# A change to a kernel

A Trainium2 kernel in Tile. Each change is traced through the code before it is run; then its result is given, and at the end why.

## The inputs

From the reference program:

~~~python
D_MODEL = 1024
BATCH = 1
SEQ = 256
DEPTH = 2
N_MIXERS = 2
N_HEADS = 16
HEAD_DIM = D_MODEL // N_HEADS
MOBA_BLOCK = 256
MOBA_TOPK = 3
Q_CHUNK = 32
ROPE_THETA = 10000.0
CONV_WIDTH = 3
D_FF = 2816
RMS_EPS = 1e-6
NEG_INF = -1e30
N_CONV_LAYERS = (DEPTH + 1) // 2
N_ATTN_LAYERS = DEPTH // 2
kernel_name = "hybrid_shortconv_moba_convffn"
_drawn_inputs = setup_inputs
def setup_inputs(seed: int = 0) -> dict:
    key = jax.random.key(seed)
    ks = jax.random.split(key, 16)
    D = D_MODEL
    f32 = jnp.float32
    def nrm(k, shape, scale):
        return jax.random.normal(k, shape, dtype=f32) * scale
    return {
        "x": nrm(ks[0], (BATCH, SEQ, D), 1.0),
        "mix_norm": 1.0 + nrm(ks[1], (DEPTH, D), 0.02),
        "sc_w_in": nrm(ks[2], (N_CONV_LAYERS, D, 3 * D), D ** -0.5),
        "sc_w_conv": nrm(ks[3], (N_CONV_LAYERS, CONV_WIDTH, D), CONV_WIDTH ** -0.5),
        "sc_w_out": nrm(ks[4], (N_CONV_LAYERS, D, D), D ** -0.5),
        "moba_w_qkv": nrm(ks[5], (N_ATTN_LAYERS, D, 3 * D), D ** -0.5),
        "moba_w_o": nrm(ks[6], (N_ATTN_LAYERS, D, D), D ** -0.5),
        "ffn_norm": 1.0 + nrm(ks[7], (DEPTH, D), 0.02),
        "ffn_w_up": nrm(ks[8], (DEPTH, D, 2 * D_FF), D ** -0.5),
        "ffn_w_conv": nrm(ks[9], (DEPTH, CONV_WIDTH, 2 * D_FF), CONV_WIDTH ** -0.5),
        "ffn_w_down": nrm(ks[10], (DEPTH, D_FF, D), D_FF ** -0.5),
        "final_norm": 1.0 + nrm(ks[11], (D,), 0.02),
    }
def setup_inputs(seed=0):
    import zlib
    import numpy as np
    out = dict(_drawn_inputs(seed))
    spreads = {}
    factors = {'ffn_norm': 3.469, 'final_norm': 2.827}
    for name, (base, spread) in spreads.items():
        noise = np.random.default_rng([zlib.crc32(name.encode()), seed]).standard_normal(out[name].shape)
        drawn = base * np.exp(spread * noise) if base else spread * noise
        out[name] = __import__('jax').numpy.asarray(drawn.astype(out[name].dtype))
    for name, factor in factors.items():
        out[name] = (out[name] * factor).astype(out[name].dtype)
    return out
~~~

## The kernel

This version passes the check below.

~~~python
from contextlib import ExitStack
import numpy as np
import concourse.bass as bass
import concourse.tile as tile
from concourse import mybir
from concourse._compat import with_exitstack
F32 = mybir.dt.float32
F32R = mybir.dt.float32r
AF = mybir.ActivationFunctionType
ALU = mybir.AluOpType
P = 128
D = 1024
T = 256
DFF = 2816
NH = 16
HD = 64
ND = D // P
NF = DFF // P
EPS = 1e-6
NEG = -1e30
U = 1024
U0 = 3 * 2 * P
LAG_MIX = 3
LAG_FFN = 4
NG = 5
LOADS = 4
SPLITS = 6
NBIG = 14
NT = 10
NPS = 7
WARM = 13
def weight_plan():
    plan = [("first", q) for q in range(4)]
    for j in range(ND):
        if j:
            plan += [("in", 0, 1, j), ("in", 0, 2, j), ("in", 0, 0, j)]
        if j >= LAG_MIX:
            plan.append(("out", 0, j - LAG_MIX))
    plan += [("out", 0, j) for j in range(ND - LAG_MIX, ND)]
    for layer in range(2):
        if layer == 1:
            plan += [("v", h, c) for h in range(2) for c in range(4)]
            for p in range(ND):
                plan += [("q", p), ("k", p)]
            plan += [("o", p) for p in range(ND)]
        for j in range(NF):
            plan += [("up", layer, 0, j), ("up", layer, 1, j)]
            if j >= LAG_FFN:
                plan.append(("down", layer, j - LAG_FFN))
        plan += [("down", layer, j) for j in range(NF - LAG_FFN, NF)]
    return plan
PLAN = weight_plan()
INDEX = {k: i for i, k in enumerate(PLAN)}
NU = len(PLAN)
WIDTH = [U0 if k[0] == "first" else U for k in PLAN]
CHUNKS = [[0], [1], [2], [3], [4]]
while CHUNKS[-1][-1] + 1 < NU:
    _s = CHUNKS[-1][-1] + 1
    CHUNKS.append(list(range(_s, min(_s + 2, NU))))
CHUNK_OF = {u: (c, sum(WIDTH[v] for v in us if v < u)) for c, us in enumerate(CHUNKS) for u in us}
CHUNK_WIDTH = [sum(WIDTH[u] for u in us) for us in CHUNKS]
CHUNK_START = [P * sum(CHUNK_WIDTH[:c]) for c in range(len(CHUNKS))]
class InOrder:
    def __init__(self, tc, engine):
        self.tc, self.engine, self.last = tc, engine, None
    def __getattr__(self, name):
        f = getattr(self.engine, name)
        def call(*args, **kw):
            r = f(*args, **kw)
            if self.last is not None:
                self.tc.add_manual_dep(
                    r.ins,
                    self.last.name,
                    mybir.DependencyInfo(
                        mybir.DependencyClass.NoSync, mybir.DependencyReason.DATA
                    ),
                    reason="issue order",
                )
            self.last = r.ins
            return r
        return call
@with_exitstack
def trunk(ctx: ExitStack, tc: tile.TileContext, x, wall, gains, small, ropes, masks, out):
    nc = tc.nc
    V, S, G, E = (InOrder(tc, e) for e in (nc.vector, nc.scalar, nc.gpsimd, nc.tensor))
    cp = ctx.enter_context(tc.tile_pool(name="cp", bufs=1))
    wp = ctx.enter_context(tc.tile_pool(name="wp", bufs=LOADS))
    ap_ = ctx.enter_context(tc.tile_pool(name="act", bufs=2))
    pp = ctx.enter_context(tc.tile_pool(name="pp", bufs=4, space=bass.MemoryType.PSUM))
    xt = [cp.tile([P, 2, T], F32, name=f"xt{i}") for i in range(4)]
    gn_c = cp.tile([P, NG * ND], F32, name="gn_c")
    sm = cp.tile([P, 3 * ND + 2 * 3 * 2 * NF], F32, name="sm")
    rope_c = cp.tile([P, 4, T], F32, name="rope_c")
    mk = cp.tile([P, P + T + 2], F32, name="mk")
    ones = cp.tile([P, P], F32, name="ones")
    def gain(i, m):
        return gn_c[:, i * ND + m : i * ND + m + 1]
    def mix_tap(t, j):
        o = t * ND + j
        return sm[:, o : o + 1]
    def ffn_tap(layer, t, half, j):
        o = 3 * ND + ((layer * 3 + t) * 2 + half) * NF + j
        return sm[:, o : o + 1]
    state = {"dma": 0, "split": 0}
    raw, hi, lo = {}, {}, {}
    def load_chunk():
        c = state["dma"]
        state["dma"] += 1
        w = CHUNK_WIDTH[c]
        raw[c] = wp.tile([P, w], F32, name=f"raw{c}", tag="raw", bufs=LOADS)
        s = CHUNK_START[c]
        nc.sync.dma_start(raw[c], wall[s : s + P * w].rearrange("(p f) -> p f", p=P))
    def split_next():
        u = state["split"]
        if u >= NU:
            return
        state["split"] += 1
        c, o = CHUNK_OF[u]
        while state["dma"] <= min(c + LOADS - 1, len(CHUNKS) - 1):
            load_chunk()
        w = WIDTH[u]
        src = raw[c][:, o : o + w]
        hi[u] = wp.tile([P, w], F32R, name=f"hi{u}", tag="hi", bufs=SPLITS)
        lo[u] = wp.tile([P, w], F32R, name=f"lo{u}", tag="lo", bufs=SPLITS)
        S.activation(hi[u], src, AF.Copy)
        V.tensor_sub(lo[u], src, hi[u].bitcast(F32))
    def unit(key):
        u = INDEX[key]
        while state["split"] <= u:
            split_next()
        return hi[u], lo[u]
    tasks = []
    def spawn(*gens):
        tasks.extend(gens)
    def slot(splits=1):
        for _ in range(splits):
            split_next()
        for g in sorted(tasks, key=lambda g: g.__name__ != "rotate"):
            if next(g, StopIteration) is StopIteration:
                tasks.remove(g)
    def bank(name, tag="b"):
        return pp.tile([P, 2, T], F32, name=name, tag=tag, bufs=4)
    class Norm:
        def __init__(self):
            self.xh, self.xl, self.acc = [None] * ND, [None] * ND, None
    def xslice(m):
        return xt[m // 2][:, m % 2, :]
    def square(i, pair, nm, engine=None):
        sq = ap_.tile([P, 2, T], F32, name=f"sq{i}_{pair}", tag="big", bufs=NBIG)
        if engine is None:
            S.activation(sq, xt[pair], AF.Square)
        else:
            engine.tensor_mul(sq, xt[pair], xt[pair])
        if pair == 0:
            nm.acc = sq
        else:
            acc = ap_.tile([P, 2, T], F32, name=f"acc{i}_{pair}", tag="big", bufs=NBIG)
            G.tensor_add(acc, nm.acc, sq)
            nm.acc = acc
    def scaled(i, pair, nm):
        for m in (2 * pair, 2 * pair + 1):
            xh = ap_.tile([P, T], F32R, name=f"xh{i}_{m}", tag=f"xh{m}", bufs=1)
            xl = ap_.tile([P, T], F32R, name=f"xl{i}_{m}", tag=f"xl{m}", bufs=1)
            S.activation(xh, xslice(m), AF.Copy, scale=gain(i, m))
            V.scalar_tensor_tensor(
                xl, xslice(m), gain(i, m), xh.bitcast(F32), op0=ALU.mult, op1=ALU.subtract
            )
            nm.xh[m], nm.xl[m] = xh, xl
    def prep(i, pair, nm):
        scaled(i, pair, nm)
        if pair:
            square(i, pair - 1, nm)
        if pair == 3:
            square(i, pair, nm)
            split_next()
            split_next()
    def table(func):
        t = ap_.tile([P, 1], F32, name="table", tag="table", bufs=1)
        S.activation(t, ones[:, 0:1], func)
    def finish_norm(i, nm, squared=False, cols=False, tag="b"):
        ps = bank(f"ss{i}", tag=tag)
        total = half_tile(f"total{i}")
        G.tensor_add(total, nm.acc[:, 0, :], nm.acc[:, 1, :])
        E.matmul(ps[:, 0, :], ones, total, start=True, stop=True)
        if cols:
            for t in range(2):
                E.matmul(
                    ps[:, 1, t : t + 1],
                    total[:, t * P : (t + 1) * P],
                    ones[:, 0:1],
                    start=False,
                    stop=True,
                    skip_group_check=True,
                )
        n = T + 2 if cols else T
        rms = ap_.tile([P, T + 2], F32, name=f"rms{i}", tag="rms", bufs=1)
        ss = ps.rearrange("p a t -> p (a t)")[:, :n]
        mean = ap_.tile([P, T + 2], F32, name=f"mean{i}", tag="mean", bufs=1)
        V.tensor_scalar(mean[:, :n], ss, 1.0 / D, EPS, op0=ALU.mult, op1=ALU.add)
        S.activation(rms[:, :n], mean[:, :n], AF.Sqrt)
        nm.r = ap_.tile([P, T + 2], F32, name=f"rstd{i}", tag="rstd", bufs=2)
        V.reciprocal(nm.r[:, :n], rms[:, :n])
        if squared:
            nm.r2 = ap_.tile([P, T], F32, name=f"rstd2{i}", tag="rstd2", bufs=1)
            V.tensor_mul(nm.r2, nm.r[:, :T], nm.r[:, :T])
    def passes(dst, w, a, start, stop):
        wh, wl = w
        ah, al = a
        kw = {"skip_group_check": True}
        E.matmul(dst, wh, ah, start=start, stop=False, **kw)
        E.matmul(dst, wh, al, start=False, stop=False, **kw)
        E.matmul(dst, wl, ah, start=False, stop=stop, **kw)
    def project(dst, w, nm, ks=range(ND), start=True):
        wh, wl = w
        for k in ks:
            s = slice(k * P, (k + 1) * P)
            passes(
                dst, (wh[:, s], wl[:, s]), (nm.xh[k], nm.xl[k]), start=start and k == 0, stop=k == ND - 1
            )
    class Accum:
        def __init__(self, name):
            self.b = [bank(f"{name}{i}", tag="a") for i in range(4)]
        def add(self, key, a, first, last, ms=range(ND)):
            wh, wl = unit(key)
            for m in ms:
                s = slice(m * P, (m + 1) * P)
                passes(
                    self.b[m // 2][:, m % 2, :],
                    (wh[:, s], wl[:, s]),
                    a,
                    start=first and m % 2 == 0,
                    stop=last,
                )
        def finish(self, keys, parts, then):
            for pair in range(4):
                for m in (2 * pair, 2 * pair + 1):
                    for n, (key, a) in enumerate(zip(keys, parts)):
                        self.add(key, a, False, n == len(keys) - 1, [m])
                V.tensor_add(xt[pair], xt[pair], self.b[pair])
                if pair:
                    then(pair - 1)
            then(3)
    def split_act(h, l, v):
        S.activation(h, v, AF.Copy)
        V.tensor_sub(l, v, h.bitcast(F32))
    def half_tile(name):
        return ap_.tile([P, T], F32, name=name, tag="t", bufs=NT)
    def pair_tile(name):
        return ap_.tile([P, 2, T], F32, name=name, tag="big", bufs=NBIG)
    def split_tiles(name):
        return tuple(
            ap_.tile([P, T], F32R, name=name + c, tag="ps" + c, bufs=NPS) for c in "hl"
        )
    def taps(y, src, w):
        S.activation(y, src, AF.Copy, scale=w(2))
        V.scalar_tensor_tensor(y[:, 1:], src[:, : T - 1], w(1), y[:, 1:], op0=ALU.mult, op1=ALU.add)
        V.scalar_tensor_tensor(y[:, 2:], src[:, : T - 2], w(0), y[:, 2:], op0=ALU.mult, op1=ALU.add)
    V.memset(ones, 1.0)
    nc.sync.dma_start(gn_c, gains)
    for i in range(4):
        nc.sync.dma_start(xt[i], x[:, 2 * i : 2 * i + 2, :])
        load_chunk()
    nc.sync.dma_start(sm, small)
    ident = mk[:, 0:P]
    causal1 = mk[:, P : P + T]
    causal0 = causal1[:, P:T]
    hmask = [mk[:, P + T + h : P + T + h + 1] for h in range(2)]
    table(AF.Sqrt)
    busy = bank("busy", tag="a")
    for _ in range(WARM):
        E.matmul(busy[:, 0, :P], ones, ones, start=True, stop=True)
    nm = Norm()
    ys = {}
    def mix_cv(j, cv_ps, out_y):
        cn, cv, y = (half_tile(f"{n}{j}") for n in ("cn", "cv", "y"))
        V.tensor_mul(cn, cv_ps[:, 0, :], nm0.r2)
        V.tensor_mul(cv, cv_ps[:, 1, :], cn)
        yield
        taps(y, cv, lambda t: mix_tap(t, j))
        G.tensor_mul(y, y, nm0.r[:, :T])
        out_y.append(y)
    def mix_b(j, b_ps, in_y):
        yield
        yb = half_tile(f"yb{j}")
        V.tensor_mul(yb, b_ps[:, 0, :], in_y[0])
        yield
        ys[j] = split_tiles(f"ys{j}")
        split_act(*ys[j], yb)
    nm0 = nm
    cv_ps, b_ps = bank("cv0"), bank("b0")
    dsts = (cv_ps[:, 0, :], cv_ps[:, 1, :], b_ps[:, 0, :])
    for q in range(4):
        scaled(0, q, nm)
        square(0, q, nm, G)
        wh, wl = unit(("first", q))
        for k2 in range(2):
            for i, dst in enumerate(dsts):
                s = slice((2 * i + k2) * P, (2 * i + k2 + 1) * P)
                k = 2 * q + k2
                passes(
                    dst, (wh[:, s], wl[:, s]), (nm.xh[k], nm.xl[k]), start=k == 0 and i != 1, stop=k == 7
                )
    for q in range(3):
        split_next()
    nc.sync.dma_start(rope_c, ropes)
    nc.sync.dma_start(mk, masks)
    box0, cv0_ps, b0_ps = [], cv_ps, b_ps
    for j in range(1, ND):
        cv_ps, b_ps, box = bank(f"cv{j}"), bank(f"b{j}"), []
        project(cv_ps[:, 0, :], unit(("in", 0, 1, j)), nm)
        if j == 1:
            finish_norm(0, nm, squared=True, tag="a")
            spawn(mix_cv(0, cv0_ps, box0), mix_b(0, b0_ps, box0))
            slot(0)
            split_next()
        else:
            slot(1 + (j == 2))
        project(cv_ps[:, 1, :], unit(("in", 0, 2, j)), nm, start=False)
        spawn(mix_cv(j, cv_ps, box))
        slot()
        project(b_ps[:, 0, :], unit(("in", 0, 0, j)), nm)
        spawn(mix_b(j, b_ps, box))
        slot()
        if j >= LAG_MIX:
            if j == LAG_MIX:
                acc = Accum("mo")
            acc.add(("out", 0, j - LAG_MIX), ys[j - LAG_MIX], j == LAG_MIX, False)
            slot()
    for j in range(ND - LAG_MIX, ND - 2):
        acc.add(("out", 0, j), ys[j], False, False)
        slot()
    while tasks:
        slot(0)
    nm = Norm()
    acc.finish(
        [("out", 0, j) for j in (ND - 2, ND - 1)],
        [ys[j] for j in (ND - 2, ND - 1)],
        lambda pair: prep(1, pair, nm),
    )
    def ffn(layer, nm, i, then):
        acc, ps = Accum(f"fo{layer}"), {}
        gus = {}
        def whole(j):
            gn, y = pair_tile(f"gn{layer}_{j}"), pair_tile(f"gy{layer}_{j}")
            s, p = half_tile(f"s{layer}_{j}"), half_tile(f"p{layer}_{j}")
            V.tensor_mul(gn, gus[j], nm.r[:, None, :T].to_broadcast([P, 2, T]))
            yield
            for h in range(2):
                taps(y[:, h, :], gn[:, h, :], lambda t: ffn_tap(layer, t, h, j))
            yield
            S.activation(s, y[:, 0, :], AF.Silu)
            V.tensor_mul(p, s, y[:, 1, :])
            yield
            ps[j] = split_tiles(f"ps{layer}_{j}")
            split_act(*ps[j], p)
        for j in range(NF):
            gu = gus[j] = bank(f"gu{layer}_{j}")
            wg, wu = unit(("up", layer, 0, j)), unit(("up", layer, 1, j))
            if j == 0:
                for ks in ((0, 1), (2, 3), (4, 5), (6, 7)):
                    project(gu[:, 0, :], wg, nm, ks)
                    project(gu[:, 1, :], wu, nm, ks, start=False)
                slot()
                slot()
            else:
                project(gu[:, 0, :], wg, nm)
                if j == 1:
                    finish_norm(i, nm)
                    table(AF.Silu)
                    spawn(whole(0))
                slot()
                project(gu[:, 1, :], wu, nm, start=False)
                spawn(whole(j))
                slot()
            if j >= LAG_FFN:
                acc.add(("down", layer, j - LAG_FFN), ps[j - LAG_FFN], j == LAG_FFN, False)
                slot()
        for j in range(NF - LAG_FFN, NF - 2):
            acc.add(("down", layer, j), ps[j], False, False)
            slot()
        while tasks:
            slot(0)
        table(AF.Sqrt)
        acc.finish(
            [("down", layer, j) for j in (NF - 2, NF - 1)],
            [ps[j] for j in (NF - 2, NF - 1)],
            then,
        )
    nm2 = Norm()
    ffn(0, nm, 1, lambda pair: prep(2, pair, nm2))
    nm = nm2
    vz = [cp.tile([P, NH, P], F32, name=f"vz{t}") for t in range(2)]
    rope = cp.tile([P, 4, T], F32, name="rope")
    for t in range(2):
        G.memset(vz[t], 0.0)
    def evac_v(half, vps):
        for t in range(2):
            src = vps[t].rearrange("p a t -> p (a t)").rearrange("p (h d) -> p h d", d=HD)
            for e in range(2):
                S.activation(
                    vz[t][:, half * 8 + e : half * 8 + 8 : 2, e * HD : (e + 1) * HD],
                    src[:, e::2, :],
                    AF.Copy,
                    scale=nm.r[:, T + t : T + t + 1],
                )
            yield
    def scale_rope():
        for i in range(4):
            G.tensor_mul(rope[:, i, :], rope_c[:, i, :], nm.r[:, :T])
            yield
    for half in range(2):
        vps = [bank(f"v{half}_{t}") for t in range(2)]
        for c in range(4):
            wh, wl = unit(("v", half, c))
            for k2 in range(2):
                k = 2 * c + k2
                s = slice(k2 * 512, (k2 + 1) * 512)
                for t in range(2):
                    ts_ = slice(t * P, (t + 1) * P)
                    dst = vps[t].rearrange("p a t -> p (a t)")
                    kw = {"skip_group_check": True}
                    E.matmul(dst, nm.xh[k][:, ts_], wh[:, s], start=k == 0, stop=False, **kw)
                    E.matmul(dst, nm.xl[k][:, ts_], wh[:, s], start=False, stop=False, **kw)
                    E.matmul(dst, nm.xh[k][:, ts_], wl[:, s], start=False, stop=k == 7, **kw)
            if half == 0 and c == 3:
                finish_norm(2, nm, cols=True)
                spawn(scale_rope())
            if c == 3:
                spawn(evac_v(half, vps))
            slot()
            if c == 3 and half == 0:
                table(AF.Exp)
    os_, qs, prs, pts = {}, {}, {}, {}
    def rotate(p, ps):
        rot, t1, qk, kz = (pair_tile(f"{n}{p}") for n in ("rot", "t1", "qk", "kz"))
        S.activation(rot[0:64], ps[64:128], AF.Copy)
        S.activation(rot[64:128], ps[0:64], AF.Copy)
        V.tensor_mul(t1, ps, rope[:, 0:2, :])
        G.tensor_mul(rot, rot, rope[:, 2:4, :])
        yield
        V.tensor_add(qk, t1, rot)
        for h in range(2):
            S.activation(kz[:, h, :], qk[:, 1, :], AF.Copy, scale=hmask[h])
        qs[p] = (qk[:, 0, :], kz)
    def scores(p):
        q, kz = qs.pop(p)
        s0 = bank(f"s0_{p}", tag="a" if p < ND - 3 else "b")
        s1 = bank(f"s1_{p}", tag="a" if p < ND - 3 else "b")
        E.matmul(s0[:, :, :P], q[:, 0:P], kz[:, :, :P], start=True, stop=True)
        E.matmul(s1, q[:, P:T], kz, start=True, stop=True)
        spawn(softmax(p, s0, s1))
    def softmax(p, s0, s1):
        sm0, sm1 = pair_tile(f"sm0_{p}"), pair_tile(f"sm1_{p}")
        mx, nmx, sums, inv = (
            ap_.tile([P, 4], F32, name=f"{n}{p}", tag=n) for n in ("mx", "nmx", "sums", "inv")
        )
        parts = [
            (2 * h + t, src[:, h, :n], dst[:, h, :n], msk)
            for h in range(2)
            for t, (src, dst, msk, n) in enumerate(((s0, sm0, causal0, P), (s1, sm1, causal1, T)))
        ]
        for c, src, dst, msk in parts:
            V.tensor_tensor_reduce(
                dst, src, msk, op0=ALU.add, op1=ALU.max, scale=1.0, scalar=-3.0e38,
                accum_out=mx[:, c : c + 1],
            )
        V.tensor_scalar(nmx, mx, -1.0, None, op0=ALU.mult)
        yield
        for c, _, dst, _ in parts:
            S.activation(dst, dst, AF.Exp, bias=nmx[:, c : c + 1], accum_out=sums[:, c : c + 1])
        yield
        V.reciprocal(inv, sums)
        for c, _, dst, _ in parts:
            V.tensor_scalar(dst, dst, inv[:, c : c + 1], None, op0=ALU.mult)
        prs[p] = (sm0, sm1)
    def transpose(p):
        sm0, sm1 = prs.pop(p)
        pts[p] = []
        for h in range(2):
            pt = bank(f"pt{p}_{h}", tag="a" if p < ND - 3 else "b").rearrange("p a t -> p (a t)")
            E.transpose(pt[:, 0:P], sm0[:, h, 0:P], ident)
            E.transpose(pt[:, P:T], sm1[:, h, 0:P], ident)
            E.transpose(pt[:, T : T + P], sm1[:, h, P:T], ident)
            sb = pair_tile(f"ptsb{p}_{h}").rearrange("p a t -> p (a t)")[:, : T + P]
            if h == 0:
                S.activation(sb, pt[:, : T + P], AF.Copy)
            else:
                V.tensor_copy(sb, pt[:, : T + P])
            pts[p].append(sb)
    def values(p):
        pt = pts.pop(p)
        o = bank(f"o{p}")
        kw = {"skip_group_check": True}
        for h in range(2):
            v0, v1 = vz[0][:, 2 * p + h, :], vz[1][:, 2 * p + h, :]
            E.matmul(o[:, 0, :], v0, pt[h][:, 0:T], start=h == 0, stop=False, **kw)
            E.matmul(o[:, 0, P:T], v1, pt[h][:, T : T + P], start=False, stop=h == 1, **kw)
        os_[p] = tuple(
            ap_.tile([P, T], F32R, name=f"o{c}{p}", tag=f"o{c}{p}", bufs=1) for c in "hl"
        )
        split_act(*os_[p], o[:, 0, :])
    def attention():
        if qs:
            scores(min(qs))
        if pts:
            values(min(pts))
        if prs:
            transpose(min(prs))
    for p in range(ND):
        qk_ps = bank(f"qk{p}")
        project(qk_ps[:, 0, :], unit(("q", p)), nm)
        slot()
        project(qk_ps[:, 1, :], unit(("k", p)), nm, start=False)
        spawn(rotate(p, qk_ps))
        slot()
        attention()
    acc = Accum("ao")
    def end(p):
        if p == 0:
            values(ND - 4)
        if p == 1:
            scores(ND - 1)
            transpose(ND - 3)
            next(tasks[-1])
        if p == 2:
            values(ND - 3)
            transpose(ND - 2)
        if p == 3:
            values(ND - 2)
            transpose(ND - 1)
        if p == 4:
            values(ND - 1)
            table(AF.Sqrt)
    for p in range(ND - 2):
        acc.add(("o", p), os_[p], p == 0, False)
        slot()
        end(p)
    nm = Norm()
    acc.finish(
        [("o", p) for p in (ND - 2, ND - 1)],
        [os_[p] for p in (ND - 2, ND - 1)],
        lambda pair: prep(3, pair, nm),
    )
    xg, squares = {}, {}
    ss_ps = None
    def add_squares(sq, first, final):
        for t in range(2):
            for h in range(2):
                E.matmul(
                    ss_ps[:, 0, t : t + 1],
                    sq[:, h, t * P : (t + 1) * P],
                    ones[:, 0:1],
                    start=first and t == 0 and h == 0,
                    stop=final and h == 1,
                    skip_group_check=True,
                )
    def then(pair):
        nonlocal ss_ps
        sq, xg[pair] = pair_tile(f"sq4_{pair}"), pair_tile(f"xg{pair}")
        squares[pair] = sq
        S.activation(sq, xt[pair], AF.Square)
        if pair in (1, 2):
            acc = squares[pair] = pair_tile(f"acc4_{pair}")
            G.tensor_add(acc, squares[pair - 1], sq)
        if pair == 3:
            ss_ps = bank("ss4")
            add_squares(squares[2], True, False)
            add_squares(squares[3], False, True)
        for h in range(2):
            S.activation(xg[pair][:, h, :], xt[pair][:, h, :], AF.Copy, scale=gain(4, 2 * pair + h))
    ffn(1, nm, 3, then)
    mean, rms, r = (ap_.tile([P, 2], F32, name=f"{n}4", tag=f"{n}4", bufs=1) for n in ("mean", "rms", "r"))
    V.tensor_scalar(mean, ss_ps[:, 0, 0:2], 1.0 / D, EPS, op0=ALU.mult, op1=ALU.add)
    S.activation(rms, mean, AF.Sqrt)
    V.reciprocal(r, rms)
    r_ps = bank("r4")
    for t in range(2):
        dg = half_tile(f"dg{t}")[:, :P]
        V.tensor_scalar(dg, ident, r[:, t : t + 1], None, op0=ALU.mult)
        E.matmul(r_ps[:, 0, t * P : (t + 1) * P], ones, dg, start=t == 0, stop=t == 1, skip_group_check=True)
    for pair in range(4):
        o = pair_tile(f"of{pair}")
        cuts = (0, 1, 2) if pair == 0 else (0, 2)
        for a, b in zip(cuts, cuts[1:]):
            V.tensor_mul(
                o[:, a:b, :], xg[pair][:, a:b, :], r_ps[:, 0:1, :].to_broadcast([P, b - a, T])
            )
            (nc.sync if pair % 2 else nc.scalar).dma_start(
                out[:, 2 * pair + a : 2 * pair + b, :], o[:, a:b, :]
            )
def shape_constants():
    half = HD // 2
    inv = np.float32(10000.0) ** (-np.arange(half, dtype=np.float32) / np.float32(half))
    ang = np.arange(T, dtype=np.float32)[:, None] * inv.astype(np.float32)[None, :]
    cos, sin = np.cos(ang).T, np.sin(ang).T
    c4 = np.concatenate([cos] * 4, 0)
    s4 = np.concatenate([-sin, -sin, sin, sin], 0)
    scale = np.float32(HD**-0.5)
    ropes = np.stack([c4 * scale, c4, s4 * scale, s4], 1).astype(np.float32)
    masks = np.zeros((P, P + T + 2), np.float32)
    masks[:, :P] = np.eye(P)
    row, col = np.arange(P)[:, None], np.arange(P)[None, :]
    masks[:, 2 * P : 3 * P] = np.where(col <= row, 0.0, NEG)
    for h in range(2):
        masks[:, P + T + h] = (np.arange(P) // 32) % 2 == h
    return ropes, masks
def kernel(**inputs):
    import concourse.bacc as bacc
    from concourse.bass_utils import run_bass_kernel_spmd
    a = {k: np.asarray(v) for k, v in inputs.items()}
    def columns(w, c):
        return w[:, c].reshape(ND, P, len(c)).transpose(1, 0, 2)
    def head_columns(base, p):
        h = base + 2 * p * HD + np.arange(2 * HD).reshape(2, 2, HD // 2)
        return h.transpose(1, 0, 2).reshape(-1)
    def weight(key):
        kind = key[0]
        if kind == "first":
            w = a["sc_w_in"][0].reshape(4, 2, P, 3, ND, P)[key[1], :, :, :, 0, :]
            return w[:, :, [1, 2, 0]].transpose(1, 2, 0, 3)
        if kind == "in":
            return columns(a["sc_w_in"][0], key[2] * D + key[3] * P + np.arange(P))
        if kind == "out":
            return a["sc_w_out"][0][key[2] * P : (key[2] + 1) * P]
        if kind == "up":
            return columns(a["ffn_w_up"][key[1]], key[2] * DFF + key[3] * P + np.arange(P))
        if kind == "down":
            return a["ffn_w_down"][key[1]][key[2] * P : (key[2] + 1) * P]
        if kind == "v":
            w = a["moba_w_qkv"][0][:, 2 * D + key[1] * 512 : 2 * D + (key[1] + 1) * 512]
            return w.reshape(ND, P, 512)[2 * key[2] : 2 * key[2] + 2].transpose(1, 0, 2)
        if kind in "qk":
            return columns(a["moba_w_qkv"][0], head_columns(D * "qk".index(kind), key[1]))
        return a["moba_w_o"][0][key[1] * P : (key[1] + 1) * P]
    units = [np.ascontiguousarray(weight(k)).reshape(P, -1) for k in PLAN]
    wall = np.concatenate(
        [np.concatenate([units[u] for u in us], 1).reshape(-1) for us in CHUNKS]
    )
    gains = np.stack(
        [a["mix_norm"][0], a["ffn_norm"][0], a["mix_norm"][1], a["ffn_norm"][1], a["final_norm"]]
    )
    small = np.concatenate(
        [a["sc_w_conv"][0].reshape(3 * ND, P), a["ffn_w_conv"].reshape(2 * 3 * 2 * NF, P)]
    ).T
    ropes, masks = shape_constants()
    arrays = {
        "x": a["x"][0].T.reshape(ND, P, T).transpose(1, 0, 2),
        "wall": wall,
        "gains": gains.reshape(NG * ND, P).T,
        "small": small,
        "ropes": ropes,
        "masks": masks,
    }
    arrays = {k: np.ascontiguousarray(v) for k, v in arrays.items()}
    nc = bacc.Bacc("TRN2", target_bir_lowering=False, num_devices=1)
    args = [
        nc.dram_tensor(n, v.shape, mybir.dt.from_np(v.dtype), kind="ExternalInput").ap()
        for n, v in arrays.items()
    ]
    args.append(nc.dram_tensor("out", (P, ND, T), F32, kind="ExternalOutput").ap())
    with tile.TileContext(nc) as tc:
        trunk(tc, *args)
    r = run_bass_kernel_spmd(nc, [arrays], core_ids=[0])
    got = np.asarray(r.results[0]["out"])
    return np.ascontiguousarray(got.transpose(2, 1, 0).reshape(1, T, D))
~~~

## The check

Each version is built for the chip and then run in the instruction-level simulator with its race detector on. The run must end, and the outputs must be finite and agree with the reference within bounds. A version can fail by a data race, a semaphore race, a deadlock, NaN or inf, wrong values, a read of memory that it has not written, or a refusal by the build. The simulator fills memory that was never written with NaN and refuses most reads of bytes that still belong to an earlier tile. Tile gives a tile its slot at its first write; tiles of one tag take their slots in the order in which the code first writes them, while other ready work may be reordered; a deadlock over slots is found when the kernel is built.

## Change 1, to the kernel above

~~~diff
--- before.py
+++ after.py
@@ -19,7 +19,7 @@
 EPS = 1e-6
 NEG = -1e30
 U = 1024
-U0 = 3 * 2 * P
+FIRST = [(0,), (1,), (2, 3), (4, 5), (6, 7)]
 LAG_MIX = 3
 LAG_FFN = 4
 NG = 5
@@ -28,9 +28,9 @@
 NBIG = 14
 NT = 10
 NPS = 7
-WARM = 13
+WARM = 11
 def weight_plan():
-    plan = [("first", q) for q in range(4)]
+    plan = [("first", ks) for ks in FIRST]
     for j in range(ND):
         if j:
             plan += [("in", 0, 1, j), ("in", 0, 2, j), ("in", 0, 0, j)]
@@ -52,8 +52,8 @@
 PLAN = weight_plan()
 INDEX = {k: i for i, k in enumerate(PLAN)}
 NU = len(PLAN)
-WIDTH = [U0 if k[0] == "first" else U for k in PLAN]
-CHUNKS = [[0], [1], [2], [3], [4]]
+WIDTH = [3 * len(k[1]) * P if k[0] == "first" else U for k in PLAN]
+CHUNKS = [[u] for u in range(len(FIRST) + 1)]
 while CHUNKS[-1][-1] + 1 < NU:
     _s = CHUNKS[-1][-1] + 1
     CHUNKS.append(list(range(_s, min(_s + 2, NU))))
@@ -157,8 +157,8 @@
             acc = ap_.tile([P, 2, T], F32, name=f"acc{i}_{pair}", tag="big", bufs=NBIG)
             G.tensor_add(acc, nm.acc, sq)
             nm.acc = acc
-    def scaled(i, pair, nm):
-        for m in (2 * pair, 2 * pair + 1):
+    def scaled(i, ms, nm):
+        for m in ms:
             xh = ap_.tile([P, T], F32R, name=f"xh{i}_{m}", tag=f"xh{m}", bufs=1)
             xl = ap_.tile([P, T], F32R, name=f"xl{i}_{m}", tag=f"xl{m}", bufs=1)
             S.activation(xh, xslice(m), AF.Copy, scale=gain(i, m))
@@ -167,7 +167,7 @@
             )
             nm.xh[m], nm.xl[m] = xh, xl
     def prep(i, pair, nm):
-        scaled(i, pair, nm)
+        scaled(i, (2 * pair, 2 * pair + 1), nm)
         if pair:
             square(i, pair - 1, nm)
         if pair == 3:
@@ -195,9 +195,7 @@
         n = T + 2 if cols else T
         rms = ap_.tile([P, T + 2], F32, name=f"rms{i}", tag="rms", bufs=1)
         ss = ps.rearrange("p a t -> p (a t)")[:, :n]
-        mean = ap_.tile([P, T + 2], F32, name=f"mean{i}", tag="mean", bufs=1)
-        V.tensor_scalar(mean[:, :n], ss, 1.0 / D, EPS, op0=ALU.mult, op1=ALU.add)
-        S.activation(rms[:, :n], mean[:, :n], AF.Sqrt)
+        S.activation(rms[:, :n], ss, AF.Sqrt, bias=eps, scale=1.0 / D)
         nm.r = ap_.tile([P, T + 2], F32, name=f"rstd{i}", tag="rstd", bufs=2)
         V.reciprocal(nm.r[:, :n], rms[:, :n])
         if squared:
@@ -256,10 +254,18 @@
         V.scalar_tensor_tensor(y[:, 1:], src[:, : T - 1], w(1), y[:, 1:], op0=ALU.mult, op1=ALU.add)
         V.scalar_tensor_tensor(y[:, 2:], src[:, : T - 2], w(0), y[:, 2:], op0=ALU.mult, op1=ALU.add)
     V.memset(ones, 1.0)
+    eps = cp.tile([P, 1], F32, name="eps")
+    V.memset(eps, EPS)
     nc.sync.dma_start(gn_c, gains)
-    for i in range(4):
-        nc.sync.dma_start(xt[i], x[:, 2 * i : 2 * i + 2, :])
+    for ks in FIRST[:-1]:
+        for k in ks:
+            if len(ks) == 1 or k % 2:
+                n = len(ks)
+                nc.sync.dma_start(
+                    xt[k // 2][:, ks[0] % 2 : ks[0] % 2 + n, :], x[:, ks[0] : ks[0] + n, :]
+                )
         load_chunk()
+    nc.sync.dma_start(xt[3], x[:, 6:8, :])
     nc.sync.dma_start(sm, small)
     ident = mk[:, 0:P]
     causal1 = mk[:, P : P + T]
@@ -289,14 +295,14 @@
     nm0 = nm
     cv_ps, b_ps = bank("cv0"), bank("b0")
     dsts = (cv_ps[:, 0, :], cv_ps[:, 1, :], b_ps[:, 0, :])
-    for q in range(4):
-        scaled(0, q, nm)
-        square(0, q, nm, G)
-        wh, wl = unit(("first", q))
-        for k2 in range(2):
+    for ks in FIRST:
+        scaled(0, ks, nm)
+        if ks[-1] % 2:
+            square(0, ks[-1] // 2, nm, G)
+        wh, wl = unit(("first", ks))
+        for n, k in enumerate(ks):
             for i, dst in enumerate(dsts):
-                s = slice((2 * i + k2) * P, (2 * i + k2 + 1) * P)
-                k = 2 * q + k2
+                s = slice((i * len(ks) + n) * P, (i * len(ks) + n + 1) * P)
                 passes(
                     dst, (wh[:, s], wl[:, s]), (nm.xh[k], nm.xl[k]), start=k == 0 and i != 1, stop=k == 7
                 )
@@ -559,9 +565,9 @@
         sq, xg[pair] = pair_tile(f"sq4_{pair}"), pair_tile(f"xg{pair}")
         squares[pair] = sq
         S.activation(sq, xt[pair], AF.Square)
-        if pair in (1, 2):
-            acc = squares[pair] = pair_tile(f"acc4_{pair}")
-            G.tensor_add(acc, squares[pair - 1], sq)
+        if pair in (1, 3):
+            acc = squares[pair - pair // 2] = pair_tile(f"acc4_{pair}")
+            (G if pair == 1 else V).tensor_add(acc, squares[pair // 2], squares[pair - pair // 2])
         if pair == 3:
             ss_ps = bank("ss4")
             add_squares(squares[2], True, False)
@@ -569,9 +575,8 @@
         for h in range(2):
             S.activation(xg[pair][:, h, :], xt[pair][:, h, :], AF.Copy, scale=gain(4, 2 * pair + h))
     ffn(1, nm, 3, then)
-    mean, rms, r = (ap_.tile([P, 2], F32, name=f"{n}4", tag=f"{n}4", bufs=1) for n in ("mean", "rms", "r"))
-    V.tensor_scalar(mean, ss_ps[:, 0, 0:2], 1.0 / D, EPS, op0=ALU.mult, op1=ALU.add)
-    S.activation(rms, mean, AF.Sqrt)
+    rms, r = (ap_.tile([P, 2], F32, name=f"{n}4", tag=f"{n}4", bufs=1) for n in ("rms", "r"))
+    S.activation(rms, ss_ps[:, 0, 0:2], AF.Sqrt, bias=eps, scale=1.0 / D)
     V.reciprocal(r, rms)
     r_ps = bank("r4")
     for t in range(2):
@@ -616,7 +621,7 @@
     def weight(key):
         kind = key[0]
         if kind == "first":
-            w = a["sc_w_in"][0].reshape(4, 2, P, 3, ND, P)[key[1], :, :, :, 0, :]
+            w = a["sc_w_in"][0].reshape(ND, P, 3, ND, P)[list(key[1]), :, :, 0, :]
             return w[:, :, [1, 2, 0]].transpose(1, 2, 0, 3)
         if kind == "in":
             return columns(a["sc_w_in"][0], key[2] * D + key[3] * P + np.arange(P))
~~~

### Trace

1. The diff, hunk by hunk.
   - `FIRST` replaces `U0`: five first units of 1, 1, 2, 2 and 2 k-blocks. `WARM` goes from 13 to 11.
   - `weight_plan`, `WIDTH` and `CHUNKS` follow `FIRST` (tag `raw`).
   - `scaled` takes a list of m, and `prep` passes two (tags `xh{m}`, `xl{m}`).
   - `finish_norm` drops `mean`. Sqrt reads PSUM with `bias=eps`.
   - A new `eps` tile, and new x loads into `xt`.
   - The first projection loops over `FIRST` (banks cv0 and b0).
   - `then` changes its pairs, dict keys and engine (tag `big`, dict `squares`).
   - The final norm uses `eps`.
   - The host `weight("first")` uses new indexing.

2. Chunks. `CHUNKS = [[u] for u in range(len(FIRST) + 1)]` gives [0]..[5], and then pairs. Widths are 384, 384, 768, 768, 768, 1024, then up to 2048. The largest tile of `raw` is still 2048 wide, so the pool does not grow. Units 0-4 are the first ones and unit 5 is ("in",0,1,1). `CHUNK_START` sums the same widths from which `wall` is concatenated, so the addresses agree.

3. Do the x loads cover all of `xt`? The trips run over `FIRST[:-1]`.
   - (0,): length 1, so `xt[0][:, 0:1, :]` from x[:, 0:1].
   - (1,): `xt[0][:, 1:2, :]` from x[:, 1:2].
   - (2,3): k=2 is skipped; k=3 loads `xt[1][:, 0:2, :]` from x[:, 2:4].
   - (4,5): `xt[2]` in the same way.
   - Afterwards `nc.sync.dma_start(xt[3], x[:, 6:8, :])`.
   
   All eight blocks land. `load_chunk()` stands in the outer loop, so chunks 0-3 fill the four `raw` slots. Splitting unit 0 wants dma at least 4, already true; splitting unit 1 loads chunk 4 into the slot of chunk 0, whose two readers were written earlier in the code.

4. First projection. `scaled(0, ks, nm)` writes xh and xl for exactly the k values the matmuls then read. `square` runs when `ks[-1] % 2`: at (1,) for pair 0, then pairs 1, 2 and 3, each once. Pair 0 is squared after both halves are loaded. `start=k == 0 and i != 1` and `stop=k == 7` keep their old meaning: the i=0 start clears the cv0 bank, and the i=1 half then overwrites on clear bits, as the Trainium skill's PSUM page describes. The slice `(i * len(ks) + n) * P` ends at 3·len·128, the unit's width.

5. Does the host layout match? `reshape(ND, P, 3, ND, P)[list(key[1]), :, :, 0, :]` mixes a list and an integer separated by slices. NumPy then puts the broadcast axis first, which is where the list axis stood: shape (n, 128, 3, 128). Reordering to [1, 2, 0] and transposing (1,2,0,3) gives (128, 3, n, 128), column (i·n + pos)·128. That is the layout the kernel slices.

6. Split slots. After five first units and three `split_next()` calls, eight splits exist over six `hi` slots. Units 6 and 7 reuse the slots of units 0 and 1, whose matmuls are already in the code. At j=1 the extra split is unit 8, which reuses unit 2. The lead over the consumer is what it was before, counted from unit ("in",0,1,1), so no cycle appears here.

7. `eps`. `V.memset(eps, EPS)` writes all of [P,1] before any Sqrt that takes it as bias; Tile orders ScalarE after that write. ScalarE may read PSUM and takes a [128,1] pointer bias by the Trainium skill's ScalarE page, with out = func(scale·in + bias), so sqrt(ss/D + EPS) has the same value as before. With `cols` the 258 columns read are all matmul-written. `eps` is created before the first `finish_norm` call, so the closure resolves. Fewer warm-up matmuls change no value.

8. `then`, pair 0: `squares[0] = sq0`. The branch is skipped and Square writes sq0.

9. `then`, pair 1. `squares[1] = sq1`, and Square fills sq1. Next comes `acc = squares[pair - pair // 2] = pair_tile(f"acc4_{pair}")`. With pair // 2 = 0 the key is 1, so `squares[1]` now names the new tile acc4_1. The following line is `tensor_add(acc, squares[pair // 2], squares[pair - pair // 2])`. Is the second input still sq1? Its lookup happens after the assignment: `squares[0]` is sq0, but `squares[1]` is acc4_1 itself. The earlier text used the local `sq`, which did not depend on the dict. So the instruction is acc4_1 = sq0 + acc4_1, and sq1 is no longer read by anyone.

10. Does anything write acc4_1 beforehand? The tile was made in the line above, and its first write is this very add. It takes one of the 14 `big` slots, used by many earlier tiles (the gn and gy tiles of layer 1, for instance). Its input is therefore memory this tile never wrote, holding an earlier tile's bytes. No line closes this.

11. `then`, pair 2: `squares[2] = sq2`, with no branch. Pair 3: pair // 2 = 1, key 2, so `squares[2]` becomes acc4_3 and the add is acc4_3 = acc4_1 + acc4_3 on VectorE. The same fault repeats, and sq2 is lost. `add_squares(squares[2], ...)` and `add_squares(squares[3], ...)` then feed the bad tile into ss4.

12. The final norm. `rms` and `r` keep distinct tags, and `ss_ps[:, 0, 0:2]` is fully written by eight matmuls, the first with `start`. The form is sound; only its data is spoiled by steps 9 to 11.

13. Weighing. Loads, layouts, splits and the Sqrt bias all close. The self-read in the G add of pair 1 is certain on every schedule, and the V add of pair 3 repeats it. Were the stale bytes let through, the last norm would be finite but wrong, or NaN. The check refuses most reads of bytes that the tile has not written, so that refusal should come first, at acc4_1.

Verdict before the run: it reads memory that it has not written, or goes out of bounds (chance of passing: 2 in 100).

### Result

The version read memory that it had not written, or went out of bounds.

~~~text
RuntimeError: Attempt to read data for sbuf tensor acc4_1_7370 (id: 1057) accessed memory that's potentially conflicting with
  - gy1_16_6709 (line 247, id: 980)
~~~

## Trying a fix

Steps 9 and 10 found this: the refused tile acc4_1_7370 is the output read as its own input, and gy1_16_6709 is the earlier holder of its bytes. A repair must read both dictionary entries before rebinding the key, which also mends acc4_3 of step 11.

~~~diff
--- before.py
+++ after.py
@@ -567,6 +567,7 @@
         S.activation(sq, xt[pair], AF.Square)
         if pair in (1, 3):
-            acc = squares[pair - pair // 2] = pair_tile(f"acc4_{pair}")
+            acc = pair_tile(f"acc4_{pair}")
             (G if pair == 1 else V).tensor_add(acc, squares[pair // 2], squares[pair - pair // 2])
+            squares[pair - pair // 2] = acc
         if pair == 3:
             ss_ps = bank("ss4")
~~~

Pair 1 now adds sq4_0 and sq4_1, and pair 3 adds acc4_1 and sq4_2, so acc4_3 and sq4_3 together carry all four squares into ss4. The function still makes ten `big` tiles, and the four output tiles bring the count to fourteen, the number of slots. The remaining risk is a fault in the final norm, which the refusal hid; its PSUM columns and `eps` are written, so this weighs little. Chance of passing: 95 in 100.

The patched version passed the check.

The pass confirms that the patch cures the fault: the squares are summed as the change intended, with no added ordering, and no part of the change is given up. "A repair must read both dictionary entries" is too strict at pair 1, where the local `sq` also holds the second input. The pair 3 add was not tested alone, and the patched version was not run on a chip.

## Why change 1 failed

The check's rule decides: most reads of bytes that still belong to an earlier tile are refused, this add's among them, and Tile gives a tile its slot at its first write. Before the change the add took its second input from the local `sq`, which no dict assignment could turn into the output.

A chip would be harmed: by the code, the final norm would sum leftover bytes in place of squares, though no chip run shows this.

The trace in hindsight. The verdict before the run was right. Step 9 decided it, by placing the dict assignment before the lookup: "`squares[1]` is acc4_1 itself". Step 10 followed this to bytes of an earlier tile and offered layer 1's gy tiles as an example, which the message bore out. The failing run stopped before the pair 3 self-read of step 11. The patched version keeps the new loads, layouts, splits and Sqrt bias, and its pass agrees with steps 2 to 7 as a whole.

To carry over. When a change stores a fresh tile under a dict key before an instruction that writes this tile and looks its operands up in that dict, work out every key with numbers and check that no input has become the output tile itself.
